# A change to a kernel

A Trainium2 kernel in Tile. Each change is traced through the code before it is run; then its result is given, and at the end why.

## The inputs

From the reference program:

~~~python
D_MODEL = 1024
BATCH = 1
SEQ = 512
DEPTH = 1
GRID_W = 64
CTX_LEN = 256
NA_HEADS = 8
NA_HEAD_DIM = 64
NA_WIN_ROWS = 8
NA_WIN_COLS = 16
GDN_HEADS = 4
GDN_HEAD_DIM = 128
GDN_CONV = 5
GDN_CHUNK = 64
D_FF = 2816
N_MOD = 9
ROPE_THETA = 10000.0
LN_EPS = 1e-6
NORM_EPS = 1e-6
DEEPNORM_ALPHA = (2 * DEPTH) ** 0.25
DEEPNORM_BETA = (8 * DEPTH) ** -0.25
NA_W = NA_HEADS * NA_HEAD_DIM
GDN_W = GDN_HEADS * GDN_HEAD_DIM
IN_SIZES = (NA_W, NA_W, NA_W, 3 * GDN_W, GDN_W, 2 * GDN_HEADS, 2 * GDN_HEADS, D_MODEL, D_MODEL)
kernel_name = 'hybrid_natten_gdn_macaron_dit_layer'
_drawn_inputs = setup_inputs
def setup_inputs(seed: int = 0) -> dict:
    key = jax.random.key(seed)
    ks = jax.random.split(key, 22)
    f32 = jnp.float32
    def nrm(k, shape, scale=1.0):
        return jax.random.normal(k, shape, f32) * scale
    n_in = sum(IN_SIZES)
    dt = jnp.exp(jax.random.uniform(ks[14], (DEPTH, 2, GDN_HEADS), f32, math.log(1e-3), math.log(1e-1)))
    return {
        'x': nrm(ks[0], (BATCH, SEQ, D_MODEL)),
        'c': nrm(ks[1], (BATCH, D_MODEL)),
        'ctx': nrm(ks[2], (BATCH, CTX_LEN, D_MODEL)),
        'c_ctx': nrm(ks[3], (D_MODEL,)),
        'w_ada': nrm(ks[4], (DEPTH, D_MODEL, N_MOD * D_MODEL), 0.5 * D_MODEL ** -0.5),
        'b_ada': nrm(ks[5], (DEPTH, N_MOD * D_MODEL), 0.02),
        'ln_g': 1.0 + nrm(ks[6], (DEPTH, 3, D_MODEL), 0.02),
        'ln_b': nrm(ks[7], (DEPTH, 3, D_MODEL), 0.02),
        'ffn1_w_in': nrm(ks[8], (DEPTH, D_MODEL, 2 * D_FF), D_MODEL ** -0.5),
        'ffn1_w_out': nrm(ks[9], (DEPTH, D_FF, D_MODEL), DEEPNORM_BETA * D_FF ** -0.5),
        'w_in': nrm(ks[10], (DEPTH, D_MODEL, n_in), D_MODEL ** -0.5),
        'na_rpb': nrm(ks[11], (DEPTH, NA_HEADS, 2 * NA_WIN_ROWS - 1, 2 * NA_WIN_COLS - 1), 0.1),
        'gdn_conv_w': nrm(ks[12], (DEPTH, GDN_CONV, 3 * GDN_W), GDN_CONV ** -0.5),
        'gdn_a_log': jnp.log(jax.random.uniform(ks[13], (DEPTH, 2, GDN_HEADS), f32, 1.0, 16.0)),
        'gdn_dt_bias': dt + jnp.log(-jnp.expm1(-dt)),
        'gdn_norm_w': 1.0 + nrm(ks[15], (DEPTH, GDN_HEAD_DIM), 0.02),
        'w_pa': nrm(ks[16], (DEPTH, NA_W, D_MODEL), NA_W ** -0.5),
        'w_pb': nrm(ks[17], (DEPTH, GDN_W, D_MODEL), GDN_W ** -0.5),
        'w_o': nrm(ks[18], (DEPTH, D_MODEL, D_MODEL), DEEPNORM_BETA * D_MODEL ** -0.5),
        'ffn2_w_in': nrm(ks[19], (DEPTH, D_MODEL, 2 * D_FF), D_MODEL ** -0.5),
        'ffn2_w_out': nrm(ks[20], (DEPTH, D_FF, D_MODEL), DEEPNORM_BETA * D_FF ** -0.5),
    }
def setup_inputs(seed=0):
    import zlib
    import numpy as np
    out = dict(_drawn_inputs(seed))
    spreads = {}
    factors = {'ctx': 5.743,
     'c_ctx': 3.452,
     'b_ada': 7.221,
     'na_rpb': 8.0,
     'gdn_a_log': 5.941,
     'gdn_dt_bias': 3.325,
     'gdn_norm_w': 8.0}
    for name, (base, spread) in spreads.items():
        noise = np.random.default_rng([zlib.crc32(name.encode()), seed]).standard_normal(out[name].shape)
        drawn = base * np.exp(spread * noise) if base else spread * noise
        out[name] = __import__('jax').numpy.asarray(drawn.astype(out[name].dtype))
    for name, factor in factors.items():
        out[name] = (out[name] * factor).astype(out[name].dtype)
    return out
~~~

## The kernel

This version passes the check below. Parts that the changes do not touch are left out, as marked.

~~~python
import math
from contextlib import ExitStack
import numpy as np
import concourse.bass as bass
import concourse.tile as tile
from concourse import mybir
F32 = mybir.dt.float32
F32R = mybir.dt.float32r
AF = mybir.ActivationFunctionType
ALU = mybir.AluOpType
AX = mybir.AxisListType.X
PSUM = bass.MemoryType.PSUM
DRAM = bass.MemoryType.DRAM
P = 128
D = 1024
KT = D // P
NX = 512
NCT = 256
NF = 22
HF = NF // 2
EPS = 1e-6
ALPHA = 2.0 ** 0.25
NEG = -1.0e30
NA_C0 = (0, 8, 24, 32)
# ... lines 25 to 27 left out
C_ID = 0
# ... lines 29 to 40 left out
    tiles, idx = [], {}
# ... lines 42 to 46 left out
WIN_COLS, WIN_IDX = _win_index()
def body(ctx, tc, I, out, dbg=None):
    nc = tc.nc
    V, S, G, T = nc.vector, nc.scalar, nc.gpsimd, nc.tensor
    dbg = dbg or {}
    def pool(name, side="left", space=None):
        kw = dict(name=name, bufs=1, reuse_waits="tile")
        if space is not None:
            kw["space"] = space
        else:
            kw["side"] = side
        g = tc.tile_pool(**kw)
        st = ExitStack()
        p = st.enter_context(g)
        return p, st.close
    uid = [0]
    def tl(p, shape, tag, bufs=1, dt=F32):
        uid[0] += 1
        return p.tile(list(shape), dt, name=f"{tag}_{uid[0]}", tag=tag, bufs=bufs)
# ... lines 66 to 70 left out
    ident = cst[:, C_ID:C_ID + P]
# ... lines 72 to 77 left out
    def rsqrt_eps(sp, src, n, scale=None):
# ... lines 79 to 93 left out
    def ln_norm(sp, dst, src, act=False, eng=V):
        mv, rs = ln_stats(sp, src)
        if act:
            nb = tl(sp, [P, 1], "nb", 4)
            V.scalar_tensor_tensor(nb[:], mv[:, 0:1], -1.0, rs[:], op0=ALU.mult, op1=ALU.mult)
            S.activation(dst, src[:], AF.Identity, bias=nb[:, 0:1], scale=rs[:, 0:1])
        else:
            eng.tensor_scalar(dst, src[:], mv[:, 0:1], rs[:, 0:1], op0=ALU.subtract, op1=ALU.mult)
    def split(src, hi, lo, eng=None):
        S.copy(hi, src)
        V.tensor_tensor(lo, src, hi.bitcast(F32), ALU.subtract)
    def to_u(tp, pp, xn, uh, ul, c0, scale, shift, bufs=1, tag="ps", pb=8):
        u32 = tl(tp, [P, KT, P], "u32", bufs)
        for hb in range(2):
            ps = tl(pp, [P, 4, P], tag, pb)
            for q in range(4):
                k = hb * 4 + q
                T.transpose(ps[:, q, :], xn[:, k * P:(k + 1) * P], ident)
            for q in range(4):
                k = hb * 4 + q
                S.activation(u32[:, k, :], ps[:, q, :], AF.Identity, bias=shift[:, k:k + 1], scale=scale[:, k:k + 1])
        split(u32[:], uh[:, :, c0:c0 + P], ul[:, :, c0:c0 + P])
    class Stream:
        def __init__(self, wp, srcs, bufs, ahead):
            self.wp, self.srcs, self.bufs, self.ahead = wp, list(srcs), bufs, ahead
            self.q, self.i, self.extra = [], 0, {}
        def fill(self, n):
            while len(self.q) < n and self.i < len(self.srcs):
                src, p, bufs = self.srcs[self.i], self.wp, self.bufs
                if isinstance(src, tuple):
                    if src[1] not in self.extra:
# ... lines 125 to 135 stand in the diff
            self.fill((self.ahead if ahead is None else ahead) + 1)
            return self.q.pop(0)
    def mm3(ps, wh, wl, uh, ul, nk=KT, kw=P):
        for k in range(nk):
            a, b = wh[:, k * kw:k * kw + P], wl[:, k * kw:k * kw + P]
# ... lines 141 to 147 stand in the diff
            hh, hl = hs[i]
            first, last = done[t] == 0, done[t] == len(hs) - 1
            done[t] += 1
            sl = slice(t * P, (t + 1) * P)
            for d in range(2):
                T.matmul(banks[t][d][:], hh[:, sl], wh[:, d * 512:(d + 1) * 512], start=first, stop=False)
            for d in range(2):
# ... lines 155 to 168 stand in the diff
            tail = [(i, ws.get(0)) for i in range(n - kl, n)]
            for t in range(ntt):
                for i, w in tail:
                    one(i, t, *w)
        return banks, tail
    def bcast_cols(pp, dst, cols, scale):
        for hb in range(2):
            ps = tl(pp, [P, 512], "ps", 8)
            for q in range(4):
                k = hb * 4 + q
                T.transpose(ps[:, q * P:(q + 1) * P], cols[:, k:k + 1].broadcast_to([P, P]), ident)
            S.activation(dst[:, hb * 512:(hb + 1) * 512], ps[:], AF.Copy, scale=scale)
    def load_ln(p, i):
        g = tl(p, [P, D], "lng")
        b = tl(p, [P, D], "lnb")
        nc.sync.dma_start(g[:], I["ln_g"][i:i + 1, :].broadcast_to([P, D]))
        nc.sync.dma_start(b[:], I["ln_b"][i:i + 1, :].broadcast_to([P, D]))
        return g, b
    def post_ln(sp, t, g, b):
        mv, rs = ln_stats(sp, t)
        V.scalar_tensor_tensor(t[:], t[:], mv[:, 0:1], g[:], op0=ALU.subtract, op1=ALU.mult)
        V.scalar_tensor_tensor(t[:], t[:], rs[:, 0:1], b[:], op0=ALU.mult, op1=ALU.add)
    def ffn_unit(tp, pp, A, B, uh, ul, n, hh, hl):
        pa = tl(pp, [P, n], "ps", 8)
        pb = tl(pp, [P, n], "ps", 8)
        mm3(pa[:], A[0], A[1], uh, ul)
        mm3(pb[:], B[0], B[1], uh, ul)
        glu(tp, pa, pb, n, hh, hl)
# ... lines 197 to 201 left out
    def dot_cols(tp, raw, crow, col, c):
        pr = tl(tp, [P, D], "adap")
# ... lines 204 to 209 left out
    def ada_gen(tp, wp, crow):
        for sec in range(2, 9):
            which = [(0, colx)] + ([(1, colc)] if sec < 5 else [])
            sl = slice(sec * 8, sec * 8 + 8)
            for k in range(KT):
                raw = tl(wp, [P, D], "wr", 3)
# ... lines 216 to 225 left out
    wp, close_wp = pool("w1")
# ... lines 227 to 229 left out
    uxh = tl(up, [P, KT, NX], "uxh", 1, F32R)
    uxl = tl(up, [P, KT, NX], "uxl", 1, F32R)
    uch = tl(up, [P, KT, NCT], "uch", 1, F32R)
    ucl = tl(up, [P, KT, NCT], "ucl", 1, F32R)
    def rows(w, ks):
        return [w[k * P:(k + 1) * P, :] for k in ks]
# ... lines 236 to 238 left out
    tp, close_tp = pool("t1")
# ... lines 240 to 245 left out
    def modulate_k(pp, kind, k):
        w, col, uh, ul, n = (0, colx, uxh, uxl, NX) if kind == "x" else (1, colc, uch, ucl, NCT)
        for sec in range(2):
            raw = tl(wp, [P, D], "wr", 3)
# ... lines 250 to 254 left out
        ps = tl(pp, [P, n], "ps", PSB[0])
# ... lines 256 to 280 left out
    w0, acc0 = [], []
    def start_f(f):
        for j in range(2):
            raw = tl(wp, [P, D], "wr", 3)
            nc.sync.dma_start(raw[:], I["up1"][2 * f + j])
            if 2 * f + j < 3:
                hi, lo = tl(wp, [P, D], "wh", 3, F32R)[:], tl(wp, [P, D], "wl", 3, F32R)[:]
            else:
                hi, lo = [tl(hxp, [P, 2, NX], "hx", HF, F32R)[:].rearrange("p a n -> p (a n)") for _ in range(2)]
# ... lines 290 to 293 left out
        (wh, wl), ps, sl = w0[i], acc0[i][:], slice(k * P, (k + 1) * P)
# ... lines 295 to 304 left out
    hx, hc = [], []
# ... lines 306 to 310 left out
    pp, close_pp = pool("pp1", space=PSUM)
    ws = Stream(wp, order1(), 3, 1)
# ... lines 313 to 323 left out
        for _ in range(n):
            next(ada, None)
    accx = [tl(ap_, [P, D], f"ax{t}") for t in range(4)]
# ... lines 327 to 331 left out
    def up_phase(hx, hc, fs):
        for f in fs:
            A, B = ws.get(), ws.get()
# ... lines 335 to 341 left out
    gp, close_gp = pool("g1")
    for kind, n, hs, acc, col in (("x", 4, hx, accx, colx), ("c", 2, hc, accc, colc)):
        g = tl(gp, [P, D], "g")
        bcast_cols(pp, g, secs(col, 2), 0.5)
        banks, tail = down(pp, ws, hs, n, 2 if kind == "x" else 0, tail if kind == "c" else ())
        for t in range(n):
            xr = tl(gp, [P, D], "xr", 1)
            nc.sync.dma_start(xr[:], tok_src(kind, t))
            for d in range(2):
                sl = slice(d * 512, (d + 1) * 512)
# ... lines 352 to 354 left out
    hx, hc = up_phase([], [], range(HF, NF))
    for _ in ada:
# ... lines 357 to 359 left out
    lp, close_lp = pool("l1")
    gx = tl(lp, [P, D], "g")
    bcast_cols(pp, gx, secs(colx, 2), 0.5)
    x1d = tl(dp, [4, P, D], "x1d")
    def evac1(p, banks, acc, out, g):
        for t in range(len(banks)):
            for d in range(2):
                sl = slice(d * 512, (d + 1) * 512)
# ... lines 368 to 370 left out
    def finish1(p, pp, kind, t, h, lng, lnb, uh, ul, tag="ps", pb=8):
        col = colx if kind == "x" else colc
        post_ln(p, h, lng, lnb)
        if kind == "x":
            nc.sync.dma_start(x1d[t], h[:])
        if f"x1{kind}" in dbg:
            nc.sync.dma_start(dbg[f"x1{kind}"][t * P:(t + 1) * P, :], h[:])
        y = tl(p, [P, D], "y1", 2)
        ln_norm(p, y[:], h, act=True)
        to_u(p, pp, y, uh, ul, t * P, secs(col, 4), secs(col, 3), 1, tag, pb)
    wp2, close_wp2 = pool("w1b")
    ws.extra["tail"] = (wp2, 4)
    bx, tail = down(pp, ws, hx, 4, KL1)
    close_hxp()
    ux, close_ux = pool("u2x", "right")
    uc, close_uc = pool("u2c", "right")
    fc, close_fc = pool("fc", "right")
    uxh = tl(ux, [P, KT, NX], "uxh", 1, F32R)
    uxl = tl(ux, [P, KT, NX], "uxl", 1, F32R)
    uch = tl(uc, [P, KT, NCT], "uch", 1, F32R)
# ... lines 391 to 399 stand in the diff
    evac1(lp, bc, accc, x1c, gc)
    close_wp2()
    close_lp()
    close_hcp()
    close_ap()
    close_wp()
    close_pp()
    pm, close_pm = pool("pm", space=PSUM)
    pg, close_pg = pool("pg", space=PSUM)
    wp, close_wp = pool("w2")
    WB = 2
    PMB = [3]
    mp, close_mp = pool("m2")
    kc = tl(mp, [P, 4, NCT], "kc")
    vc = tl(mp, [P, 2, 512], "vc")
    obd = tl(dp, [4, P, NX], "obd")
# ... lines 416 to 431 stand in the diff
        return ws.get()
    def win_x(w, halves=1):
        px = tl(pm, [P, NX], "pm", PMB[0])
        n = NX // halves
        for i in range(halves):
            mm3(px[:, i * n:(i + 1) * n], w[0], w[1], uxh[:, :, i * n:(i + 1) * n], uxl[:, :, i * n:(i + 1) * n])
        return px
    def win_c(w):
# ... lines 440 to 445 stand in the diff
    beta = tl(gd, [P, 2, 6, 4], "beta")
    gcum = tl(gd, [P, 2, 6, 4], "gcum")
    eg = tl(gd, [P, 2, 6, 4], "eg")
    neg = tl(gd, [P, 2, 6, 4], "neg")
    egt = tl(gd, [P, 2, 6, 4], "egt")
    etg = tl(gd, [P, 2, 6, 4], "etg")
    ktok = [tl(gd, [P, 6, P], "ktok", 4) for _ in range(4)]
# ... lines 453 to 458 stand in the diff
    aex = tl(ga_, [P, 8], "aex")
    nc.sync.dma_start(aex[:], I["a_log"].broadcast_to([P, 8]))
    cw = tl(ga_, [P, 12, 5], "cw")
# ... lines 462 to 468 stand in the diff
    def decay():
        wh, wl = win_w("ab", 0)
        abT = tl(ga_, [P, 772], "convc", 2)
        px = win_x((wh, wl))
        S.copy(abT[0:16, NCT:NCT + NX], px[0:16, :])
        pc = win_c((wh, wl))
        S.copy(abT[0:16, 0:NCT], pc[0:16, :])
        ps = tl(pg, [P, 2, 6, 16], "pg", 5)
        for d, ch in enumerate((FWD_CH, BWD_CH)):
            for s in range(6):
                T.transpose(ps[:, d, s, :], abT[0:16, ch[s] * P:(ch[s] + 1) * P], ident[0:16, 0:16])
        ta = tl(ga_, [P, 2, 6, 4], "ta")
        for d in range(2):
            S.activation(beta[:, d], ps[:, d, :, 8 + 4 * d:12 + 4 * d], AF.Exp, scale=-1.0)
            V.tensor_tensor(ta[:, d], ps[:, d, :, 4 * d:4 * d + 4], dtb[:, None, 4 * d:4 * d + 4].to_broadcast([P, 6, 4]), ALU.add)
# ... lines 484 to 507 left out
        ps = tl(pg, [P, 2, 24], "pg", 5)
        for d, c in enumerate((C_U, C_L)):
            T.matmul(ps[:, d, :], cst[:, c:c + P], ta[:, d].rearrange("p s h -> p (s h)"), start=True, stop=True)
        V.tensor_copy(gcum[:].rearrange(fl), ps[:])
        ps = tl(pg, [P, 2, 24], "pg", 5)
        for d, c in enumerate((C_SL, C_SF)):
            T.matmul(ps[:, d, :], cst[:, c:c + P], gcum[:, d].rearrange("p s h -> p (s h)"), start=True, stop=True)
        S.activation(egt[:].rearrange(fl), ps[:], AF.Exp)
        V.tensor_tensor(etg[:].rearrange(fl), ps[:], gcum[:].rearrange(fl), ALU.subtract)
        S.activation(etg[:], etg[:], AF.Exp)
        S.activation(eg[:], gcum[:], AF.Exp)
        V.tensor_scalar(neg[:], eg[:], -1.0, None, op0=ALU.mult)
# ... lines 520 to 526 stand in the diff
            S.copy(R[:, 2:258], pc[:])
        S.copy(R[:, 262:774], px[:])
        S.activation(C[:, lo:], R[:, lo:772], AF.Copy, scale=cw[:, j, 0:1])
        for i in range(1, 5):
            V.scalar_tensor_tensor(C[:, lo:], R[:, lo + i:772 + i], cw[:, j, i:i + 1], C[:, lo:], op0=ALU.mult, op1=ALU.add)
        S.activation(C[:, lo:], C[:, lo:], AF.Silu)
        return C
    def to_tok(C, lo, n):
        ps = tl(pg, [P, n, P], "pg", 5)
        for t in range(n):
            T.transpose(ps[:, t, :], C[:, lo + t * P:lo + (t + 1) * P], ident)
        return ps
    def l2n(ps, dst, n):
        sq = tl(ga_, [P, 4, P], "sq", 2)
        S.activation(sq[:, 0:n], ps[:], AF.Square)
        ss = tl(ga_, [P, 4], "ss", 2)
        V.tensor_reduce(ss[:, 0:n], sq[:, 0:n], AX, ALU.add)
        rs = rsqrt_eps(ga_, ss[:, 0:n], n)
        V.tensor_tensor(dst, ps[:], rs[:, :, None].to_broadcast([P, n, P]), ALU.mult)
    def rot(kn, dst):
        t1 = tl(ga_, [P, 4, P], "t1")
        t2 = tl(ga_, [P, 4, P], "t2")
        V.tensor_tensor(t1[:], kn[:], rope[:, 0], ALU.mult)
        kv = kn[:].rearrange("p t (a h f) -> p (t a) h f", a=2, h=2)
        sv = rope[:, 1].rearrange("p t (a h f) -> p (t a) h f", a=2, h=2)
        tv = t2[:].rearrange("p t (a h f) -> p (t a) h f", a=2, h=2)
# ... lines 553 to 618 stand in the diff
    pm, close_pm = pool("pmb", space=PSUM)
    pgq, close_pgq = pool("pgb", space=PSUM)
    PMB[0] = 2
    gq, close_gq = pool("gq")
    def mats_of(s):
        return [(0, FWD_CH[s], 0), (0, FWD_CH[s], 1), (1, BWD_CH[s], 0), (1, BWD_CH[s], 1)]
    def gram(p, s, bd, g):
        mats = mats_of(s)
        gr = tl(pgq, [P, 4, P], "pq", 2)
        for m, (d, c, i) in enumerate(mats):
            T.transpose(gr[:, m, :], gcum[:, d, s, 2 * p + i:2 * p + i + 1].broadcast_to([P, P]), ident)
        Dt = tl(gq, [P, 4, P], "Dt", 2)
        for m, (d, c, i) in enumerate(mats):
            msk = cst[:, (C_MF if d == 0 else C_MB):][:, 0:P]
            V.scalar_tensor_tensor(Dt[:, m], gr[:, m], gcum[:, d, s, 2 * p + i:2 * p + i + 1], msk, op0=ALU.subtract, op1=ALU.add)
# ... lines 634 to 649 left out
    def base_inverse(bd, rd):
        L = tl(gq, [P, 32, 32], "L")
# ... lines 652 to 657 left out
        for q in range(4):
            dst = tr[32 * q:32 * q + 32] if q < 2 else L[32 * q:32 * q + 32]
# ... lines 660 to 674 left out
    Tts = [tl(gq, [P, 4, P], f"Tt{i}") for i in range(4)]
    for t in T6s + Tts:
        G.memset(t[:], 0.0)
    inv_n = [0]
    def inverse(g, rd, Bt):
        T0 = tl(gq, [P, 4, 32], "T0", 2)
        T1 = tl(gq, [P, 4, 32], "T1", 2)
        for dst, m in ((T1, 0), (T0, 2)):
            nc.sync.dma_start(dst[:, m:m + 2], bass.AP(rd.tensor, rd.offset + (g + 4 * m) * 4096, [[32, P], [4 * 4096, 2], [1, 32]]))
        fl = lambda t, m: t[:, m:m + 2].rearrange("p m c -> p (m c)")
        V.transpose(fl(T0, 0), fl(T1, 0))
        V.transpose(fl(T1, 2), fl(T0, 2))
        blk = [slice(32 * b, 32 * b + 32) for b in range(4)]
        T6, Tt = T6s[inv_n[0] % 2], Tts[inv_n[0] % 4]
        inv_n[0] += 1
        sysm = lambda b: slice(0, 2) if b % 2 else slice(2, 4)
        for b, r in enumerate(blk):
            o = 32 * (b % 2)
            G.tensor_copy(T6[r, :, o:o + 32], T0[r])
            G.tensor_copy(Tt[r, :, 32 * b:32 * b + 32], T1[r])
        py = tl(pgq, [P, 2, 32], "pi", 2)
        for i in range(2):
            for b, r in enumerate(blk):
                q, m = blk[b ^ 1], i if b % 2 else 2 + i
                T.matmul(py[r, i, :], Bt[q, m, r], T0[q, m, :], start=True, stop=True, tile_position=(32 * (b ^ 1), 32 * b))
        Y = tl(gq, [P, 2, 32], "Y2", 2)
        V.tensor_copy(Y[:], py[:])
        p0 = tl(pgq, [P, 2, 32], "pi", 2)
        p1 = tl(pgq, [P, 2, 32], "pi", 2)
        for i in range(2):
            for b, r in enumerate(blk):
                m = i if b % 2 else 2 + i
                T.matmul(p0[r, i, :], T1[r, m, :], Y[r, i, :], start=True, stop=True, tile_position=(32 * b, 32 * b))
        for i in range(2):
            for b, r in enumerate(blk):
                m = i if b % 2 else 2 + i
                T.matmul(p1[blk[b ^ 1], i, :], Y[r, i, :], T1[r, m, :], start=True, stop=True, tile_position=(32 * b, 32 * (b ^ 1)))
# ... lines 712 to 716 left out
        hb = [slice(0, 64), slice(64, 128)]
        py = tl(pgq, [P, 2, 64], "pi", 2)
# ... lines 719 to 737 left out
    def scan_step(p, s, Tt, At, Sst):
# ... lines 739 to 751 left out
        pv = tl(pgq, [P, 4, P], "pc", 2)
        for m in range(4):
            T.matmul(pv[:, m, :], Tt[:, m], rs[m], start=True, stop=True)
        vn = tl(gq, [P, 4, P], "vn", 2)
# ... lines 756 to 770 left out
        if s >= 2:
# ... lines 772 to 782 left out
            else:
                V.tensor_tensor(ot[:], ot[:], o2[:], ALU.add)
                G.tensor_tensor(oacc[:, cf - 2], oacc[:, cf - 2], ot[:, 0:2], ALU.add)
                G.tensor_tensor(oacc[:, cb - 2], oacc[:, cb - 2], ot[:, 2:4], ALU.add)
        return Sn
    def gdn_out(p):
        oacc = oaccs[p]
        for t2 in range(2):
            o = oacc[:, 2 * t2:2 * t2 + 2].rearrange("p t i c -> p (t i) c")
            sq = tl(gq, [P, 4, P], "r", 2)
            S.activation(sq[:], o, AF.Square)
            ss = tl(gq, [P, 4], "ss", 2)
            V.tensor_reduce(ss[:], sq[:], AX, ALU.add)
            rs = rsqrt_eps(gq, ss[:], 4, 1.0 / 128.0)
            V.tensor_tensor(o, o, rs[:, :, None].to_broadcast([P, 4, P]), ALU.mult)
        for i in range(2):
            ps = tl(pgq, [P, 4, P], "pc", 2)
            for t in range(4):
                T.transpose(ps[:, t, :], oacc[:, t, i, :], ident)
            o = tl(gq, [P, NX], "otmp")
            S.activation(o[:], ps[:].rearrange("p t c -> p (t c)"), AF.Copy, scale=nw[:, 0:1])
            nc.sync.dma_start(obd[2 * p + i], o[:])
    Sst = [None, None]
    res, rds, inv = {}, {}, {}
    def grams(bi):
        bd = tl(dp, [16 * MSTR], f"bd{bi}")[:]
        rds[bi] = tl(dp, [64, 1024], f"rd{bi}")[:]
        for j in range(4):
            res[(bi, j)] = gram(j % 2, 2 * bi + j // 2, bd, j)
        return base_inverse(bd, rds[bi])
    def step(gen, n=8):
        for _ in range(n):
            next(gen, None)
# ... lines 816 to 843 left out
    scan_of(1, 2)
    scan_of(1, 3)
    inv_of(2, 2)
    inv_of(2, 3)
    for j in range(4):
# ... lines 849 to 866 stand in the diff
    close_gd()
    close_pgq()
# ... lines 869 to 962 stand in the diff
    close_pg()
    close_pm()
    pp, close_pp = pool("pp3", space=PSUM)
    wp, close_wp = pool("w3")
    x2p, close_x2p = pool("x2")
    x2 = [tl(x2p, [P, D], f"x2{t}") for t in range(4)]
    up, close_up = pool("u3")
    uxh = tl(up, [P, KT, NX], "uxh", 1, F32R)
    uxl = tl(up, [P, KT, NX], "uxl", 1, F32R)
    lp, close_lp = pool("l3")
    gx = tl(lp, [P, D], "gx")
    bcast_cols(pp, gx, secs(colx, 5), 0.5)
    lng, lnb = load_ln(lp, 1)
    ws = Stream(wp, rows(I["w_o"], range(KT)), 5, 2)
    banks, _ = down(pp, ws, [(yh[:, k], yl[:, k]) for k in range(KT)], 4, 4)
    for t in range(4):
        xr = tl(lp, [P, D], "xr", 2)
        nc.sync.dma_start(xr[:], x1d[t])
        h = x2[t]
        for d in range(2):
            sl = slice(d * 512, (d + 1) * 512)
            V.tensor_tensor(h[:, sl], banks[t][d][:], gx[:, sl], ALU.mult)
        V.scalar_tensor_tensor(h[:], xr[:], ALPHA, h[:], op0=ALU.mult, op1=ALU.add)
        post_ln(lp, h, lng, lnb)
        if "x2" in dbg:
            nc.sync.dma_start(dbg["x2"][t * P:(t + 1) * P, :], h[:])
        y = tl(lp, [P, D], "y1", 2)
        ln_norm(lp, y[:], h)
        to_u(lp, pp, y, uxh, uxl, t * P, secs(colx, 7), secs(colx, 6), 1)
    close_lp()
    close_yp()
    hp2, close_hp2 = pool("h2", "right")
    tp, close_tp = pool("t2")
    hs = []
    ws = Stream(wp, [I["up2"][i] for i in range(2 * NF)] + rows(I["dn2"], range(NF)), 5, 2)
    for f in range(NF):
        A, B = ws.get(), ws.get()
        h = (tl(hp2, [P, NX], "hh", NF, F32R), tl(hp2, [P, NX], "hl", NF, F32R))
        if f < 2:
            for i in range(2):
                sl = slice(256 * i, 256 * i + 256)
                ffn_unit(tp, pp, A, B, uxh[:, :, sl], uxl[:, :, sl], 256, h[0][:, sl], h[1][:, sl])
        else:
            ffn_unit(tp, pp, A, B, uxh, uxl, NX, *h)
        hs.append(h)
    close_tp()
    close_up()
    lp, close_lp = pool("l4")
    gx = tl(lp, [P, D], "gx")
    bcast_cols(pp, gx, secs(colx, 8), 0.5)
    lng, lnb = load_ln(lp, 2)
    banks, _ = down(pp, ws, hs, 4, 4)
    for t in range(4):
        h = tl(lp, [P, D], "h4", 2)
        for d in range(2):
            sl = slice(d * 512, (d + 1) * 512)
            V.tensor_tensor(h[:, sl], banks[t][d][:], gx[:, sl], ALU.mult)
        V.scalar_tensor_tensor(h[:], x2[t][:], ALPHA, h[:], op0=ALU.mult, op1=ALU.add)
        post_ln(lp, h, lng, lnb)
        nc.sync.dma_start(out[t * P:(t + 1) * P, :], h[:])
    close_lp()
    close_hp2()
    close_x2p()
    close_wp()
    close_pp()
    close_dp()
    close_cp()
def _consts():
    i = np.arange(P)
    c = np.zeros((P, C_N), np.float32)
    c[:, C_ID:C_ID + P] = np.eye(P)
    c[:, C_ONE:C_ONE + P] = 1.0
    c[:, C_U:C_U + P] = i[:, None] <= i[None, :]
    c[:, C_L:C_L + P] = i[:, None] >= i[None, :]
    c[:, C_MF:C_MF + P] = np.where(i[:, None] <= i[None, :], 0.0, NEG)
    c[:, C_MB:C_MB + P] = np.where(i[:, None] >= i[None, :], 0.0, NEG)
    c[P - 1, C_SL:C_SL + P] = 1.0
    c[0, C_SF:C_SF + P] = 1.0
    r, q = (i % 32)[:, None], np.arange(32)[None, :]
# ... lines 1042 to 1045 left out
def _rope():
# ... lines 1047 to 1051 left out
    C = np.stack([cos, cos], 2).reshape(NX, P)
# ... lines 1053 to 1055 left out
def _mtiles(w):
    K, N = w.shape
    return w.reshape(K // P, P, N // P, P).transpose(2, 1, 0, 3).reshape(N // P, P, K)
# ... lines 1059 to 1069 left out
def layout(inputs):
# ... lines 1071 to 1081 left out
    for n, k in (("up1", "ffn1_w_in"), ("up2", "ffn2_w_in")):
        t = _mtiles(g[k][0])
        a[n] = np.stack([t[:NF], t[NF:]], 1).reshape(2 * NF, P, D)
    a["dn1"] = g["ffn1_w_out"][0]
    a["dn2"] = g["ffn2_w_out"][0]
    w = g["w_in"][0]
    cols = np.concatenate([np.arange(c, c + P) for c in WIN_COLS])
    a["win"] = _mtiles(w[:, cols])
    ab = np.zeros((D, P), np.float32)
    ab[:, :16] = w[:, SEC["ab"]:SEC["ab"] + 16]
    a["wab"] = _mtiles(ab)[0]
    a["conv_w"] = g["gdn_conv_w"][0].reshape(5, 12, P).transpose(2, 1, 0)
    a["a_log"] = g["gdn_a_log"][0].reshape(1, 8)
# ... lines 1095 to 1101 stand in the diff
    import concourse.bacc as _bacc
    from concourse.bass_utils import run_bass_kernel_spmd as _run
    nc = _bacc.Bacc("TRN2", target_bir_lowering=False, num_devices=1)
    arrays, I = {}, {}
    for name, a in layout(inputs).items():
        arrays[f"in_{name}_dram"] = a
        I[name] = nc.dram_tensor(f"in_{name}_dram", a.shape, mybir.dt.from_np(a.dtype), kind="ExternalInput").ap()
    out = nc.dram_tensor("out_0_dram", (NX, D), F32, kind="ExternalOutput").ap()
    with tile.TileContext(nc) as tc:
        with ExitStack() as ctx:
            body(ctx, tc, I, out)
    r = _run(nc, [arrays], core_ids=[0])
    return r.results[0]["out_0_dram"].reshape(1, NX, D)
~~~

## The check

Each version is built for the chip and then run in the instruction-level simulator with its race detector on. The run must end, and the outputs must be finite and agree with the reference within bounds. A version can fail by a data race, a semaphore race, a deadlock, NaN or inf, wrong values, a read of memory that it has not written, or a refusal by the build. The simulator fills memory that was never written with NaN and refuses most reads of bytes that still belong to an earlier tile. Tile gives a tile its slot at its first write; tiles of one tag take their slots in the order in which the code first writes them, while other ready work may be reordered; a deadlock over slots is found when the kernel is built. The race detector takes semaphore waits and drains, with what follows from them, as order. Queue order serves between TensorE's matmuls and transposes, except in the row-tile case below; on another engine it does not order a compute instruction's write after an earlier compute instruction's read, whatever the distance. It also counts as data races, when nothing orders them, two engines on one PSUM bank and 32-partition quadrant, reads included; two matmuls from different row tiles of one tiling mode into one bank and quadrant; and two Pool instructions in which different Q7 cores both read or both write the same 16 partitions, the cores being counted from each operand's start partition. A wait on an engine's compute instruction covers its earlier compute instructions. Most reads of SBUF or PSUM bytes last written under another tensor's name are refused, padding included.

## Change 1, to the kernel above

~~~diff
--- before.py
+++ after.py
@@ -125,11 +125,12 @@
                         return
                     p, bufs = self.extra[src[1]]
                     src = src[0]
+                n = src.shape[-1]
                 raw = tl(self.wp, [P, D], "wr", min(self.bufs, 3))
-                nc.sync.dma_start(raw[:], src)
+                nc.sync.dma_start(raw[:, 0:n], src)
                 hi = tl(p, [P, D], "wh", bufs, F32R)
                 lo = tl(p, [P, D], "wl", bufs, F32R)
-                split(raw[:], hi[:], lo[:])
+                split(raw[:, 0:n], hi[:, 0:n], lo[:, 0:n])
                 self.q.append((hi, lo))
                 self.i += 1
         def get(self, ahead=None):
@@ -141,7 +142,7 @@
             T.matmul(ps, a, uh[:, k, :], start=(k == 0), stop=False)
             T.matmul(ps, a, ul[:, k, :], start=False, stop=False)
             T.matmul(ps, b, uh[:, k, :], start=False, stop=(k == nk - 1))
-    def down(pp, ws, hs, ntt, kl, pre=()):
+    def down(pp, ws, hs, ntt, kl, pre=(), between=None):
         banks = [[tl(pp, [P, 512], "ps", 8) for _ in range(2)] for _ in range(ntt)]
         done = [0] * ntt
         def one(i, t, wh, wl):
@@ -155,14 +156,13 @@
                 T.matmul(banks[t][d][:], hh[:, sl], wl[:, d * 512:(d + 1) * 512], start=False, stop=False)
             for d in range(2):
                 T.matmul(banks[t][d][:], hl[:, sl], wh[:, d * 512:(d + 1) * 512], start=False, stop=last)
-        for i, w in pre:
+        n = len(hs) - len(pre)
+        for j, (i, w) in enumerate(list(pre) + [(i, None) for i in range(n - kl)]):
+            w = w or ws.get()
             for t in range(ntt):
                 one(i, t, *w)
-        n = len(hs) - len(pre)
-        for i in range(n - kl):
-            w = ws.get()
-            for t in range(ntt):
-                one(i, t, *w)
+            if between:
+                between(j)
         tail = []
         if kl:
             ws.fill(kl)
@@ -391,9 +391,12 @@
     ucl = tl(uc, [P, KT, NCT], "ucl", 1, F32R)
     lng, lnb = load_ln(fc, 0)
     evac1(lp, bx, accx, accx, gx)
-    bc, _ = down(pp, ws, hc, 2, 0, tail)
-    for t in range(4):
-        finish1(fc, pp, "x", t, accx[t], lng, lnb, uxh, uxl)
+    def between(j):
+        if j in FIN1:
+            t = FIN1.index(j)
+            finish1(fc, pp, "x", t, accx[t], lng, lnb, uxh, uxl)
+    FIN1 = (0, 2, 5, 8)
+    bc, _ = down(pp, ws, hc, 2, 0, tail, between)
     x1c = [tl(fc, [P, D], f"x1c{t}") for t in range(2)]
     gc = tl(lp, [P, D], "g")
     bcast_cols(pp, gc, secs(colc, 2), 0.5)
@@ -416,16 +419,17 @@
     zd = tl(dp, [4, P, NX], "zd")
     gad = tl(dp, [8, P, NX], "gad")
     gbd = tl(dp, [8, P, NX], "gbd")
-    order = []
+    order = [("z", m) for m in range(4)]
     for h in range(4):
         order += [("k", h), ("v", h), ("q", h), ("ka", h), ("va", h)]
     order += [("ab", 0)]
-    order += [("z", m) for m in range(4)]
     for m in range(8):
         order += [("ga", m), ("gb", m)]
     for m in range(4):
         order += [("qa", m), ("ka", m), ("va", m)]
-    ws = Stream(wp, [I["wab"] if n == "ab" else I["win"][WIN_IDX[(n, m)]] for n, m in order], WB, 1)
+    order += [(n, m) for n in ("pb", "pa") for m in range(8)]
+    src = [I["wab"] if n == "ab" else I["w" + n][m] if n in ("pa", "pb") else I["win"][WIN_IDX[(n, m)]] for n, m in order]
+    ws = Stream(wp, [(w, "a") if j < 24 and j % 3 == 2 else w for j, w in enumerate(src)], WB, 2)
     names = iter(order)
     def win_w(name, m):
         assert next(names) == (name, m)
@@ -440,6 +444,13 @@
         pc = tl(pm, [P, NCT], "pm", PMB[0])
         mm3(pc[:], w[0], w[1], uch, ucl)
         return pc
+    def fill_spill(p, name, m, dst):
+        px = win_x(win_w(name, m))
+        t = tl(p, [P, NX], "spill", 2)
+        S.activation(t[:], px[:], AF.Tanh, scale=0.5)
+        if name == "z":
+            V.scalar_tensor_tensor(t[:], t[:], 1.0, px[:], op0=ALU.add, op1=ALU.mult)
+        nc.sync.dma_start(dst[m], t[:])
     gd, close_gd = pool("gd")
     nw = tl(gd, [P, 1], "nw")
     nc.sync.dma_start(nw[:], I["norm_w"])
@@ -453,6 +464,8 @@
     vtok = [tl(gd, [P, 6, P], "vtok", 4) for _ in range(4)]
     kT = [tl(gd, [P, 6, P], "kT", 4) for _ in range(4)]
     qT = [tl(gd, [P, 4, P], "qT", 4) for _ in range(4)]
+    wa_, close_wa = pool("w2a")
+    ws.extra["a"] = (wa_, 1)
     ga_, close_ga = pool("ga")
     dtb = tl(ga_, [P, 8], "dtb")
     nc.sync.dma_start(dtb[:], I["dt_bias"].broadcast_to([P, 8]))
@@ -462,7 +475,8 @@
     nc.sync.dma_start(cw[:], I["conv_w"])
     rope = tl(ga_, [P, 2, 4, P], "rope")
     nc.sync.dma_start(rope[:], I["rope"])
-    convr = [tl(ga_, [P, 776], f"convr{i}") for i in range(2)]
+    NR = 3
+    convr = [tl(ga_, [P, 776], f"convr{i}") for i in range(NR)]
     for t in convr:
         for a, b in ((0, 2), (258, 262), (774, 776)):
             G.memset(t[:, a:b], 0.0)
@@ -520,7 +534,7 @@
     cvn = [0]
     def conv(px, pc, j):
         C = tl(ga_, [P, 772], "convc", 2)
-        R = convr[cvn[0] % 2]
+        R = convr[cvn[0] % NR]
         cvn[0] += 1
         lo = 260 if pc is None else 0
         if pc is not None:
@@ -553,66 +567,69 @@
         V.tensor_tensor(tv[:, :, 0], kv[:, :, 1], sv[:, :, 0], ALU.mult)
         V.tensor_tensor(tv[:, :, 1], kv[:, :, 0], sv[:, :, 1], ALU.mult)
         G.tensor_tensor(dst, t1[:], t2[:], ALU.add)
-    def prep_k(C, h):
+    def unit_k(h):
+        w = win_w("k", h)
+        C = conv(win_x(w), win_c(w), 4 + h)
+        yield
         ps = to_tok(C, 0, 2)
         l2n(ps, ktok[h][:, 0:2], 2)
         ps = to_tok(C, 260, 4)
         kn = tl(ga_, [P, 4, P], "kn", 2)
         l2n(ps, kn[:], 4)
         rot(kn, ktok[h][:, 2:6])
+        yield
         for c0, n in ((0, 2), (2, 4)):
             ps = tl(pg, [P, n, P], "pg", 5)
             for t in range(n):
                 T.transpose(ps[:, t, :], ktok[h][:, c0 + t, :], ident)
             S.copy(kT[h][:, c0:c0 + n], ps[:])
-    def prep_v(C, h):
+    def unit_v(h):
+        w = win_w("v", h)
+        C = conv(win_x(w), win_c(w), 8 + h)
+        yield
         for c0, lo, n in ((0, 0, 2), (2, 260, 4)):
             ps = to_tok(C, lo, n)
             S.copy(vtok[h][:, c0:c0 + n], ps[:])
-    def prep_q(C, h):
+    def unit_q(h):
+        C = conv(win_x(win_w("q", h)), None, h)
+        yield
         ps = to_tok(C, 260, 4)
         kn = tl(ga_, [P, 4, P], "kn", 2)
         l2n(ps, kn[:], 4)
         rot(kn, kn[:])
+        yield
         ps = tl(pg, [P, 4, P], "pg", 5)
         for t in range(4):
             T.transpose(ps[:, t, :], kn[:, t, :], ident)
         S.activation(qT[h][:], ps[:], AF.Copy, scale=128.0 ** -0.5)
-    def fill_kc(m):
+    def unit_kc(m):
         pc = win_c(win_w("ka", m))
         S.copy(kc[:, m], pc[:])
-    def fill_vc(m):
+        yield
+    def unit_vc(m):
         pc = win_c(win_w("va", m))
         c = tl(ga_, [P, NCT], "vsc")
         S.copy(c[:], pc[:])
+        yield
         ps = tl(pg, [P, 2, P], "pg", 5)
         for q in range(2):
             T.transpose(ps[:, q, :], c[:, q * P:(q + 1) * P], ident)
         V.tensor_copy(vc[:, :, m * P:(m + 1) * P], ps[:])
-    def mix_k(w, px, h):
-        prep_k(conv(px, win_c(w), 4 + h), h)
-    def mix_v(w, px, h):
-        prep_v(conv(px, win_c(w), 8 + h), h)
-    wk = win_w("k", 0)
-    pk = win_x(wk)
-    wv = win_w("v", 0)
-    pv = win_x(wv)
+    for m in range(4):
+        fill_spill(ga_, "z", m, zd)
     for t in range(2):
         finish1(fc, pg, "c", t, x1c[t], lng, lnb, uch, ucl, "pg", 5)
-    mix_k(wk, pk, 0)
-    mix_v(wv, pv, 0)
     close_fc()
+    units = []
     for h in range(4):
-        if h:
-            w = win_w("k", h)
-            mix_k(w, win_x(w), h)
-            w = win_w("v", h)
-            mix_v(w, win_x(w), h)
-        prep_q(conv(win_x(win_w("q", h)), None, h), h)
-        fill_kc(h)
-        fill_vc(h)
+        units += [unit_k(h), unit_v(h), unit_q(h), unit_kc(h), unit_vc(h)]
+    for j in range(len(units) + 3):
+        for lag in (0, 1, 3):
+            if 0 <= j - lag < len(units):
+                next(units[j - lag], None)
     decay()
     close_ga()
+    close_wa()
     close_uc()
     close_pg()
     close_pm()
@@ -849,18 +866,9 @@
         scan_of(2, j)
     for p in range(2):
         gdn_out(p)
-    def fill_spill(name, m, dst):
-        px = win_x(win_w(name, m))
-        t = tl(gq, [P, NX], "spill", 2)
-        S.activation(t[:], px[:], AF.Tanh, scale=0.5)
-        if name == "z":
-            V.scalar_tensor_tensor(t[:], t[:], 1.0, px[:], op0=ALU.add, op1=ALU.mult)
-        nc.sync.dma_start(dst[m], t[:])
-    for m in range(4):
-        fill_spill("z", m, zd)
     for m in range(8):
-        fill_spill("ga", m, gad)
-        fill_spill("gb", m, gbd)
+        fill_spill(gq, "ga", m, gad)
+        fill_spill(gq, "gb", m, gbd)
     if "ob" in dbg:
         nc.sync.dma_start(dbg["ob"].rearrange("p m t -> m p t"), obd)
     close_gq()
@@ -869,94 +877,101 @@
     close_pm()
     pm, close_pm = pool("pmc", space=PSUM)
     pg, close_pg = pool("pgc", space=PSUM)
-    PMB[0] = 3
+    PMB[0] = 2
     np_, close_npj = pool("nproj")
-    ka = tl(np_, [P, 4, NX], "ka")
-    qa = tl(np_, [P, 4, 4, P], "qa")
-    vw = tl(np_, [P, 4, 2, 512], "vw")
-    oa = tl(np_, [P, 4, NX], "oa")
-    for m in range(4):
+    oah = tl(np_, [P, 4, NX], "oah", 1, F32R)
+    oal = tl(np_, [P, 4, NX], "oal", 1, F32R)
+    obh = tl(np_, [P, 4, NX], "obh", 1, F32R)
+    obl = tl(np_, [P, 4, NX], "obl", 1, F32R)
+    yb = tl(np_, [P, KT, NX], "yb")
+    def att_proj(m):
         px = win_x(win_w("qa", m))
-        S.activation(qa[:, m].rearrange("p b (r c) -> p r b c", c=16), px[:].rearrange("p (r b c) -> p r b c", b=4, c=16), AF.Copy, scale=0.125)
+        qa = tl(np_, [P, 4, P], "qa", 2)
+        S.activation(qa[:].rearrange("p b (r c) -> p r b c", c=16), px[:].rearrange("p (r b c) -> p r b c", b=4, c=16), AF.Copy, scale=0.125)
         px = win_x(win_w("ka", m))
-        S.copy(ka[:, m], px[:])
+        ka = tl(np_, [P, NX], "ka", 2)
+        S.copy(ka[:], px[:])
         px = win_x(win_w("va", m))
         w = tl(np_, [P, 4, 8, 32], "vst", 2)
         pv = px[:].rearrange("p (r c) -> p r c", c=64)
         for b in range(4):
             S.copy(w[:, b], pv[:, :, NA_C0[b]:NA_C0[b] + 32])
         wf = w[:].rearrange("p b r c -> p b (r c)")
+        vw = tl(np_, [P, 4, 2, P], "vw", 2)
         for hb in range(2):
-            ps = tl(pg, [P, 4, P], "pg", 5)
+            ps = tl(pg, [P, 4, P], "pt", 2)
             for q in range(4):
                 b, kt = hb * 2 + q // 2, q % 2
                 T.transpose(ps[:, q, :], wf[:, b, kt * P:(kt + 1) * P], ident)
-            V.tensor_copy(vw[:, hb * 2:hb * 2 + 2, :, m * P:(m + 1) * P].rearrange("p b k c -> p (b k) c"), ps[:])
-    npl, close_np = pool("nap")
-    for b in range(4):
-        bias = tl(npl, [P, 8, 256], "bias", 2)
-        nc.sync.dma_start(bias[:], I["na_bias"][(0, 1, 1, 2)[b]])
-        po = tl(pg, [P, 4, P], "pg", 5)
-        for h in range(8):
-            hp, r = h // 2, slice((h % 2) * 64, (h % 2) * 64 + 64)
-            tp_ = ((h % 2) * 64, 0)
-            ps = tl(pm, [P, 512], "pm", 3)
-            kx = ka[r, hp].rearrange("p (r c) -> p r c", c=64)[:, :, NA_C0[b]:NA_C0[b] + 32]
-            T.matmul(ps[:, 0:256], qa[r, hp, b], kx, start=True, stop=True, tile_position=tp_)
-            T.matmul(ps[:, 256:512], qa[r, hp, b], kc[r, hp], start=True, stop=True, tile_position=tp_)
-            V.tensor_tensor(ps[:, 0:256], ps[:, 0:256], bias[:, h], ALU.add)
-            nm = tl(npl, [P, 1], "nm", 4)
-            V.tensor_reduce(nm[:], ps[:], AX, ALU.max, negate=True)
-            pr = tl(npl, [P, 512], "pr", 3)
-            sm = tl(npl, [P, 1], "sm", 4)
-            S.activation(pr[:], ps[:], AF.Exp, bias=nm[:], accum_out=sm[:])
-            V.reciprocal(sm[:], sm[:])
-            V.tensor_scalar(pr[:], pr[:], sm[:], None, op0=ALU.mult)
-            pt = tl(pg, [P, 4, P], "pg", 5)
+            V.tensor_copy(vw[:, hb * 2:hb * 2 + 2].rearrange("p b k c -> p (b k) c"), ps[:])
+        bias = tl(np_, [P, 3, 2, 256], "bias", 2)
+        nc.sync.dma_start(bias[:], I["na_bias"][:, :, 2 * m:2 * m + 2, :].rearrange("t p h k -> p t h k"))
+        return qa, ka, vw, bias
+    def attend(m, qa, ka, vw, bias):
+        po = tl(pg, [P, 4, P], "po", 1)
+        for b in range(4):
+            pts = []
+            for i in range(2):
+                r = slice(i * 64, i * 64 + 64)
+                ps = tl(pg, [P, 512], "sc", 3)
+                kx = ka[r].rearrange("p (r c) -> p r c", c=64)[:, :, NA_C0[b]:NA_C0[b] + 32]
+                T.matmul(ps[:, 0:256], qa[r, b], kx, start=True, stop=True, tile_position=(i * 64, 0))
+                T.matmul(ps[:, 256:512], qa[r, b], kc[r, m], start=True, stop=True, tile_position=(i * 64, 0))
+                V.tensor_tensor(ps[:, 0:256], ps[:, 0:256], bias[:, (0, 1, 1, 2)[b], i], ALU.add)
+                nm = tl(np_, [P, 1], "nm", 4)
+                V.tensor_reduce(nm[:], ps[:], AX, ALU.max, negate=True)
+                pr = tl(np_, [P, 512], "pr", 3)
+                sm = tl(np_, [P, 1], "sm", 4)
+                S.activation(pr[:], ps[:], AF.Exp, bias=nm[:], accum_out=sm[:])
+                V.reciprocal(sm[:], sm[:])
+                V.tensor_scalar(pr[:], pr[:], sm[:], None, op0=ALU.mult)
+                pt = tl(pg, [P, 4, P], "pt", 2)
+                for q in range(4):
+                    T.transpose(pt[:, q, :], pr[:, q * P:(q + 1) * P], ident)
+                pT = tl(np_, [P, 4, P], "pT", 4)
+                S.copy(pT[:], pt[:])
+                pts.append(pT)
             for q in range(4):
-                T.transpose(pt[:, q, :], pr[:, q * P:(q + 1) * P], ident)
-            pT = tl(npl, [P, 4, P], "pT", 3)
-            S.copy(pT[:], pt[:])
-            f = slice(h * 64, h * 64 + 64)
-            for q in range(4):
-                vv = vw[:, b, q, f] if q < 2 else vc[:, q - 2, f]
-                T.matmul(po[r, hp, :], vv, pT[:, q, :], start=(q == 0), stop=(q == 3), tile_position=(0, (h % 2) * 64))
-        V.tensor_copy(oa[:].rearrange("p m (r b c) -> p m r b c", b=4, c=16)[:, :, :, b, :],
-                      po[:].rearrange("p m (r c) -> p m r c", c=16))
-    if "oa" in dbg:
-        nc.sync.dma_start(dbg["oa"], oa[:])
-    close_np()
+                for i, pT in enumerate(pts):
+                    f = slice(i * 64, i * 64 + 64)
+                    vv = vw[:, b, q, f] if q < 2 else vc[:, q - 2, m * P + i * 64:m * P + i * 64 + 64]
+                    T.matmul(po[f, b, :], vv, pT[:, q, :], start=(q == 0), stop=(q == 3), tile_position=(0, i * 64))
+        oa = tl(np_, [P, NX], "oa", 2)
+        V.tensor_copy(oa[:].rearrange("p (r b c) -> p r b c", b=4, c=16), po[:].rearrange("p b (r c) -> p r b c", c=16))
+        if "oa" in dbg:
+            nc.sync.dma_start(dbg["oa"][:, m], oa[:])
+        split(oa[:], oah[:, m], oal[:, m])
+    ready = att_proj(0)
+    for m in range(4):
+        ob = tl(np_, [P, NX], "ob", 2)
+        nc.sync.dma_start(ob[:], obd[m])
+        z = tl(np_, [P, NX], "z", 2)
+        nc.sync.dma_start(z[:], zd[m])
+        V.scalar_tensor_tensor(ob[:], z[:], 0.5, ob[:], op0=ALU.mult, op1=ALU.mult)
+        split(ob[:], obh[:, m], obl[:, m])
+    for m in range(4):
+        attend(m, *ready)
+        if m < 3:
+            ready = att_proj(m + 1)
+    def gated(name, gd, m, oh, ol):
+        wh, wl = win_w(name, m)
+        gt = tl(np_, [P, NX], "gt", 2)
+        nc.sync.dma_start(gt[:], gd[m])
+        ps = tl(pm, [P, NX], "pm", PMB[0])
+        mm3(ps[:], wh, wl, oh, ol, 4)
+        return gt, ps
+    for m in range(8):
+        gt, ps = gated("pb", gbd, m, obh, obl)
+        V.scalar_tensor_tensor(yb[:, m], gt[:], 1.0, ps[:], op0=ALU.add, op1=ALU.mult)
     close_ux()
     yp, close_yp = pool("yp", "right")
     yh = tl(yp, [P, KT, NX], "yh", 1, F32R)
     yl = tl(yp, [P, KT, NX], "yl", 1, F32R)
-    gp, close_gp = pool("merge")
-    oah = tl(gp, [P, 4, NX], "oah", 1, F32R)
-    oal = tl(gp, [P, 4, NX], "oal", 1, F32R)
-    ob = tl(gp, [P, 4, NX], "ob")
-    nc.sync.dma_start(ob[:], obd.rearrange("m p t -> p m t"))
-    obh = tl(gp, [P, 4, NX], "obh", 1, F32R)
-    obl = tl(gp, [P, 4, NX], "obl", 1, F32R)
-    split(oa[:], oah[:], oal[:])
-    for m in range(4):
-        z = tl(gp, [P, NX], "z", 2)
-        nc.sync.dma_start(z[:], zd[m])
-        V.scalar_tensor_tensor(ob[:, m], z[:], 0.5, ob[:, m], op0=ALU.mult, op1=ALU.mult)
-    split(ob[:], obh[:], obl[:])
-    ws = Stream(wp, [I["wpab"][m] for m in range(8)], WB, 1)
     for m in range(8):
-        wh, wl = ws.get()
-        ys = []
-        for j, (oh, ol, gd) in enumerate(((oah, oal, gad), (obh, obl, gbd))):
-            gt = tl(gp, [P, NX], f"gt{j}", 2)
-            nc.sync.dma_start(gt[:], gd[m])
-            ps = tl(pm, [P, NX], "pm", PMB[0])
-            mm3(ps[:], wh[:, j * 512:(j + 1) * 512], wl[:, j * 512:(j + 1) * 512], oh, ol, 4)
-            V.scalar_tensor_tensor(gt[:], gt[:], 1.0, ps[:], op0=ALU.add, op1=ALU.mult)
-            ys.append(gt)
-        V.tensor_tensor(ys[0][:], ys[0][:], ys[1][:], ALU.add)
-        split(ys[0][:], yh[:, m], yl[:, m])
-    close_gp()
+        gt, ps = gated("pa", gad, m, oah, oal)
+        V.scalar_tensor_tensor(gt[:], gt[:], 1.0, ps[:], op0=ALU.add, op1=ALU.mult)
+        V.tensor_tensor(yb[:, m], yb[:, m], gt[:], ALU.add)
+        split(yb[:, m], yh[:, m], yl[:, m])
     close_npj()
     close_mp()
     close_wp()
@@ -1095,7 +1110,8 @@
     a["dt_bias"] = g["gdn_dt_bias"][0].reshape(1, 8)
     a["norm_w"] = g["gdn_norm_w"][0].reshape(P, 1)
     a["na_bias"] = _na_bias(g["na_rpb"][0])
-    a["wpab"] = np.concatenate([_mtiles(g["w_pa"][0]), _mtiles(g["w_pb"][0])], -1)
+    a["wpa"] = _mtiles(g["w_pa"][0])
+    a["wpb"] = _mtiles(g["w_pb"][0])
     a["w_o"] = g["w_o"][0]
     return {k: np.ascontiguousarray(v) for k, v in a.items()}
 def kernel(**inputs):
~~~

### Trace

**Step 1. Hunks in order.**
- `Stream.fill`: DMA and `split` narrowed to `0:n` of "wr", "wh", "wl".
- `down`: pre and main loops merged, with a `between(j)` hook.
- `finish1` for x runs inside the c `down`; PSUM tag "ps" (8) in `pp`.
- `order`: z first, pb and pa appended; entries j<24 with j%3==2 go to extra pool "a"; `ahead` 2, `WB` 2.
- `fill_spill` moved up and takes a pool; tag "spill".
- Pool `w2a` with `ws.extra["a"] = (wa_, 1)`.
- `convr` 2 → 3 tiles.
- prep functions become generators run with lags 0, 1, 3; tags "convc" (2), "kn" (2), "vsc" (1), "pm" (3), "pg" (5).
- ga and gb spills stay in `gq`.
- Attention per head pair: "pm" 2, "pt" 2, "po" 1, "sc" 3; interleaved PV matmuls; `gated`, `yb`.
- `layout`: `wpa`, `wpb` of width 512.

**Step 2. Narrowed weights.** For pa and pb, n=512. `mm3(..., 4)` reads `wh[:, k*128:k*128+128]` for k=0..3, so columns 0..511, all written by `split`. Other sources have n=1024 as before.

**Step 3. `between` and "ps".** `bx` holds 8 slots until `evac1` reads them, which precedes the c `down`. `bc` then takes 4 banks. Each `to_u` uses 2 tiles, released after the activations, so at most 6 of 8 are needed for progress. The merged loop has `len(hs)` trips; HF=11 gives j=0..10, which covers FIN1 (0, 2, 5, 8). The build-up of `hc` and `KL1` is left out. `w or ws.get()` keeps a pre tuple, since a non-empty tuple is true.

**Step 4. Can three queued weights exhaust the slots?** `get` fills to 3 and pops 1. For j<24 any three consecutive entries hold one "a" tile (bufs 1) and two `wp` tiles (bufs 2). Get 0 fills 0, 1 (wp) and 2 (a). Get 1 fills 3, which needs entry 0's slot; entry 0's matmuls are already written. Get 3 fills 5 (a), after entry 2's use in get 2. Get 21 fills 23, the last "a" entry (va3), consumed before `close_wa()`.

From get 24 on, entries 24, 25, 26 are all in `wp` with 2 slots. The split of 26 is written before the matmuls of 24 but needs 24's slot. Those matmuls depend only on split 24 and a "pm" slot. Tile may move ready work of other tags ahead, so the matmuls run and free the slot. Raw "wr" (2): raw 26 waits on split 24, already done. No cycle is forced. The first `ws.get` comes after `ws.extra["a"]` is set.

**Step 5. Lagged units, "convc".** Units: k=5h, v=5h+1, q=5h+2, kc, vc. Code order:
- j=0: C0 (k0).
- j=1: C1 (v0), then k0 stage 1 reads C0.
- j=2: C2 (q0) takes C0's slot, then v0 stage 1 reads C1.
- j=3: kc0; q0 stage 1; k0 stage 2.
- j=5: k1 writes C3 in C1's slot; vc0 stage 1; q0 stage 2.

Every reader precedes the slot's reuse. "kn": k0 at j=1, q0 at j=3 (read at j=5), k1 at j=6 replacing k0's, q1 at j=8 replacing q0's. "vsc": written j=4, read j=5, next written j=9. The last trip j=22 calls `next` on the finished unit 19 harmlessly; q3 (unit 17) ends at j=20. `ucl` is written by `finish1` "c" before unit k0 reads it, and z reads only `uxh`/`uxl`.

**Step 6. `convr` with NR=3.** Calls run k, v, q per head, so R0 is k, R1 is v, R2 is always q. For q, `lo=260`, and the taps read `R[:, 260:776]`. Columns 258:262 and 774:776 come from the memset and 262:774 from `S.copy`. Columns 2:258 of R2 stay unwritten and unread.

**Step 7. PSUM banks in attention.** `pmc` 2; `pgc` pt 2 + po 1 + sc 3; the total is 8 banks, each tile 2 KiB per partition. The two score matmuls of one `ps` share row tile `i*64`; i=0 and i=1 get separate "sc" tiles.

**Step 8. Do interleaved PV groups clear each other's bits?** For each b the order is (q0,i0) start, (q0,i1) start, then q1..q3 alternating. i=0 writes partitions 0–63 and i=1 writes 64–127 of `po[f, b, :]`. The Trainium skill, page "PSUM — Partial Sum Buffer", states that a start clears bits for the bank on the written quadrants only, and that groups in different quadrants are independent. The start for b+1 clears bits of finished groups but leaves their data. Both groups use row tile 0. `po` is read once after b=3, all 4×128 columns written.

**Step 9. Indices.** Head 2m+i: `ka[r]`, `kc[r, m]`, `vw[:, b, q, f]` and `vc[..., m*P+i*64]` match the old `hp`, `r`, `f`. `bias[:, t, i]` comes from `na_bias[t, p, 2m+i]` with 256-element runs; partition stays in dim 0. `oa` column r*64+b*16+c matches the old scatter. In `gated`, the parameter `gd` is `gbd` or `gad`, written by the spills. `yb[:, m]` is written in the pb loop before the pa loop adds to it. `zd` is written early and read after `gdn_out`; the `order` names match the calls qa, ka, va ×4, pb ×8, pa ×8.

**Step 10. SBUF in `nproj`, KiB per partition.** oah/oal/obh/obl 32, yb 16, qa 4, ka 4, vst 8, vw 8, bias 12, pr 6, pT 8, oa 4, ob 4, z 4, gt 4: 114. Beside it: `wp` 24, `mp` 8, `ux` 32 (later `yp` 32). That is 178, plus constants whose size is left out, against about 208 from the Trainium skill, page "SBUF — State Buffer". The old merge phase held 48 + 52 + 64 = 164.

**Step 11. SBUF in the GDN prep phase.** `gd`: ktok, vtok, kT 12 each, qT 8, small ≈1: 45. `ga_`: rope 4, convr 9.1, convc 6, sq 4, t1/t2 4, kn 4, vsc 1, spill 4: ≈36.5. `w2a` 8, `wp` 24, `mp` 8, `ux` 32, `uc` 16: ≈170. `fc` is open through the z spills: lng/lnb 8, y1 8, u32 4, x1c 8 = 28, giving ≈198. Growth is 8+3+4 = 15. Constants and the decay temporaries are left out, so the exact total cannot be formed; the printed part leaves about 10 KiB. Pool closes nest: `ga_`, then `w2a`, then later `gd`.

**Step 12. Weighing.** No printed line forces a race, an unwritten read or a wrong index. The riskiest new access is the interleaved accumulation into `po`, closed by `tile_position=(0, i * 64)` with `po[f, b, :]` on disjoint quadrants. The remaining risks are the space of step 11 (refusal) and the three-deep queue on two slots of step 4 (deadlock), neither certain. The version is forecast to pass.

Verdict before the run: it passes the check (chance of passing: 66 in 100).

### Result

The version deadlocked.

~~~text
DeadlockException: Deadlock detected!
Tile xr_562_2635 (needed by I-2636, InstDMACopy from kernel.py::349) is waiting for a slot of tag 'xr' of pool 'g1' (bufs=1); all of that tag's slots are held by xr_561_2629.
Tile ps_414_1244 (needed by I-1246, InstMatmult from kernel.py::142) is waiting for a slot of tag 'ps' of pool 'pp1' (bufs=8); all of that tag's slots are held by ps_377_1095, ps_383_1112, ps_389_1129, ps_392_1137, ps_393_1138, ps_399_1202, ps_405_1219, ps_411_1236.
Tile wh_149_588 (needed by I-590, InstTensorCopy from kernel.py::103) is waiting for a slot of tag 'wh' of pool 'w1' (bufs=3); all of that tag's slots are held by wh_140_570, wh_143_576, wh_146_582.
Tile wr_157_604 (needed by I-605, InstDMACopy from kernel.py::130) is waiting for a slot of tag 'wr' of pool 'w1' (bufs=3); all of that tag's slots are held by wr_148_586, wr_151_592, wr_154_598.
If the tiles on a line above must be live at the same time, raise bufs= for their tag or give some of them another tag.
  line 1126, in kernel: with tile.TileContext(nc) as tc:
~~~

## Trying a fix

The trace missed this. `Stream.fill(self, n)` tests `while len(self.q) < n`, and the new `n = src.shape[-1]` overwrites that count with 1024, so a fill that enters the loop runs to the end of its sources or to a pool not yet opened. The message shows it in pool `w1`: tiles wr_148, wr_151, wr_154 and wr_157 begin at 586, 592, 598 and 604, six apart, with no matmul between. wh_149 waits on wh_140, wh_143 and wh_146; wr_157 waits on wr_148, wr_151 and wr_154, and wr_148 needs wh_149. Likely the matmuls that would free wh_140 need work whose own "wr" tiles are coded behind these fills. The "ps" and "xr" lines likely follow. A repair must keep the count intact; a separate width name does that and keeps narrow weights.

~~~diff
--- before.py
+++ after.py
@@ -126,10 +126,10 @@
                     p, bufs = self.extra[src[1]]
                     src = src[0]
-                n = src.shape[-1]
+                width = src.shape[-1]
                 raw = tl(self.wp, [P, D], "wr", min(self.bufs, 3))
-                nc.sync.dma_start(raw[:, 0:n], src)
+                nc.sync.dma_start(raw[:, 0:width], src)
                 hi = tl(p, [P, D], "wh", bufs, F32R)
                 lo = tl(p, [P, D], "wl", bufs, F32R)
-                split(raw[:, 0:n], hi[:, 0:n], lo[:, 0:n])
+                split(raw[:, 0:width], hi[:, 0:width], lo[:, 0:width])
                 self.q.append((hi, lo))
                 self.i += 1
~~~

Each fill again stops at the requested count, so the early `w1` stream takes the order it had before the change, and pa and pb still load 512 columns. The patch adds no tile and no bytes. What the early stop hid is the later part: three queued weights on two `w2` slots from entry 24. This forces no failure on the printed lines, so passing is more likely than not. Chance of passing: 77 in 100.

The patched version passed the check.

The pass confirms that the overwritten count was the fault, and that three queued weights on two `w2` slots and the space of step 11 are accepted; the patched version was not run on a chip. It does not settle the links to the "ps" and "xr" waits, which the cause marks as likely since they rest on left-out lines. The patch cures the fault for the check and gives up no overlap and no part of the change. No other printed place needs mending.

## Why change 1 failed

The rule that decides the case is the check's: tiles of one tag are first written in the order in which the code writes them. A "wr" tile written later in the code, such as `raw = tl(wp, [P, D], "wr", 3)` in `ada_gen`, cannot pass the queued weights; the call that gives `ada_gen` its pool is left out, so that this pool is `w1` is inferred.

Before the change nothing in the loop assigned `n`. It stayed the count the caller asked for, which in a plain `get()` is `ahead + 1`, or 2 for `Stream(wp, order1(), 3, 1)`, so matmuls that free slots stood in the code between the fills. The message's advice to raise `bufs` would leave the bound overwritten.

On a chip. The build stops while the instructions are being ordered, so no program exists and nothing reaches a chip.

The trace in hindsight. Step 2 examined the hunk only as a width: "For pa and pb, n=512 ... Other sources have n=1024 as before." It took `n` for a new name, although `fill` already used it as its loop bound.

Step 4 is therefore false for the failing version: "`get` fills to 3 and pops 1" and "Get 0 fills 0, 1 (wp) and 2 (a)" do not hold there, nor do its later counts of what each get fills. They hold in the patched version. No step followed `fill` for the earlier stream in pool `w1`, which uses the same code. Step 12's list of remaining risks is therefore incomplete: the only deadlock it names is the three-deep queue of step 4.

That queue remains in the patched version, with `ahead` 2 and `WB` 2 throughout, and the run passed. Step 4's reading that no cycle is forced there holds, and the space of step 11 led to no refusal. The sums of steps 10 and 11 recount correctly.

To carry over. When a change adds an assignment inside a loop, check the name against the function's parameters and the loop condition. When the helper is shared, as `Stream.fill` is, rerun it by hand for its earliest caller, not only for the caller that the change was written for.
